# A change to a kernel

A Trainium2 kernel in Tile. Each change is traced through the code before it is run; then its result is given, and at the end why.

## The inputs

From the reference program:

~~~python
D_MODEL = 1024
BATCH = 1
SEQ = 512
DEPTH = 2
GRID_W = 64
CTX_LEN = 256
EPS = 1e-6
NA_HEADS = 8
NA_HEAD_DIM = 64
NA_WIDTH = NA_HEADS * NA_HEAD_DIM
NA_WIN_R = 8
NA_WIN_C = 16
NA_QBLOCK_C = 16
NA_KBAND_C = NA_QBLOCK_C + NA_WIN_C
POOL_WINDOWS = (2, 4, 8, 16)
POOL_GROUP = 128
POOL_WIDTH = POOL_GROUP * len(POOL_WINDOWS)
MLA_HEADS = 8
MLA_NOPE = 64
MLA_ROPE = 32
MLA_V = 64
MLA_Q_RANK = 512
MLA_KV_RANK = 256
MLA_QBLOCK = 128
ROPE_BASE = 10000.0
N_BRANCH = 3
BRANCH_W = 512
D_FF = 2816
CONV_W = 3
IN_SIZES = (NA_WIDTH, NA_WIDTH, NA_WIDTH, POOL_WIDTH, MLA_Q_RANK, MLA_KV_RANK, MLA_ROPE, N_BRANCH * D_MODEL)
IN_COLS = 3 * NA_WIDTH + POOL_WIDTH + MLA_Q_RANK + MLA_KV_RANK + MLA_ROPE + N_BRANCH * D_MODEL
kernel_name = 'hybrid_dit_na_pool_mla_block'
_drawn_inputs = setup_inputs
def setup_inputs(seed: int = 0) -> dict:
    key = jax.random.key(seed)
    ks = jax.random.split(key, 24)
    f32 = jnp.float32
    def nrm(k, shape, s):
        return jax.random.normal(k, shape, f32) * s
    def gain(k, n):
        return 1.0 + 0.05 * jax.random.normal(k, (DEPTH, n), f32)
    return {
        'x': nrm(ks[0], (BATCH, SEQ, D_MODEL), 1.0),
        'c': nrm(ks[1], (BATCH, D_MODEL), 1.0),
        'ctx': nrm(ks[2], (BATCH, CTX_LEN, D_MODEL), 1.0),
        'c_ctx': nrm(ks[3], (D_MODEL,), 1.0),
        'w_ada': nrm(ks[4], (DEPTH, D_MODEL, 6 * D_MODEL), 0.5 * D_MODEL ** -0.5),
        'b_ada': nrm(ks[5], (DEPTH, 6 * D_MODEL), 0.02),
        'norm_pre1': gain(ks[6], D_MODEL),
        'norm_post1': gain(ks[7], D_MODEL),
        'norm_pre2': gain(ks[8], D_MODEL),
        'norm_post2': gain(ks[9], D_MODEL),
        'w_in': nrm(ks[10], (DEPTH, D_MODEL, IN_COLS), D_MODEL ** -0.5),
        'na_rpb': nrm(ks[11], (DEPTH, NA_HEADS, 2 * NA_WIN_R - 1, 2 * NA_WIN_C - 1), 0.1),
        'pool_w': nrm(ks[12], (DEPTH, len(POOL_WINDOWS), POOL_GROUP, POOL_GROUP), POOL_GROUP ** -0.5),
        'pool_scale': 1.0 + 0.1 * jax.random.normal(ks[13], (DEPTH, POOL_WIDTH), f32),
        'mla_q_norm': gain(ks[14], MLA_Q_RANK),
        'w_uq': nrm(ks[15], (DEPTH, MLA_Q_RANK, MLA_HEADS * (MLA_NOPE + MLA_ROPE)), MLA_Q_RANK ** -0.5),
        'mla_kv_norm': gain(ks[16], MLA_KV_RANK),
        'w_ukv': nrm(ks[17], (DEPTH, MLA_KV_RANK, MLA_HEADS * (MLA_NOPE + MLA_V)), MLA_KV_RANK ** -0.5),
        'w_branch': nrm(ks[18], (DEPTH, N_BRANCH, BRANCH_W, D_MODEL), BRANCH_W ** -0.5),
        'w_o': nrm(ks[19], (DEPTH, D_MODEL, D_MODEL), D_MODEL ** -0.5),
        'w_up': nrm(ks[20], (DEPTH, D_MODEL, 2 * D_FF), D_MODEL ** -0.5),
        'conv_w': nrm(ks[21], (DEPTH, CONV_W, 2 * D_FF), CONV_W ** -0.5),
        'conv_b': nrm(ks[22], (DEPTH, 2 * D_FF), 0.02),
        'w_down': nrm(ks[23], (DEPTH, D_FF, D_MODEL), D_FF ** -0.5),
    }
def setup_inputs(seed=0):
    import zlib
    import numpy as np
    out = dict(_drawn_inputs(seed))
    spreads = {}
    factors = {'norm_post1': 2.743,
     'norm_post2': 2.789,
     'na_rpb': 8.0,
     'mla_q_norm': 8.0,
     'mla_kv_norm': 8.0,
     'conv_b': 5.55}
    for name, (base, spread) in spreads.items():
        noise = np.random.default_rng([zlib.crc32(name.encode()), seed]).standard_normal(out[name].shape)
        drawn = base * np.exp(spread * noise) if base else spread * noise
        out[name] = jnp.asarray(drawn.astype(out[name].dtype))
    for name, factor in factors.items():
        out[name] = (out[name] * factor).astype(out[name].dtype)
    return out
~~~

## The kernel

This version passes the check below. Parts that the changes do not touch are left out, as marked.

~~~python
import math
from contextlib import ExitStack
import concourse.bass as bass
import concourse.tile as tile
from concourse import mybir
from concourse.masks import make_identity
F32 = mybir.dt.float32
F32R = mybir.dt.float32r
AF = mybir.ActivationFunctionType
ALU = mybir.AluOpType
AX = mybir.AxisListType
PSUM = bass.MemoryType.PSUM
DRAM = bass.MemoryType.DRAM
D = 1024
KD = 8
SX = 512
SC = 256
NL = 2
EPS = 1e-6
FF = 2816
NFT = FF // 128
NEG = -1.0e30
ATT_SCALE = 96 ** -0.5
W_Q, W_K, W_V, W_U, W_CQ, W_CKV, W_KR, W_G = 0, 4, 8, 12, 16, 20, 22, 23
NWIN = 47
BIAS_OF_BLOCK = (0, 1, 1, 2)
BAND0 = (0, 8, 24, 32)
class Sched:
    def __init__(self):
        self.t = 0.0
    def run(self, gens):
        live = [[p, n, 0.0, g, None] for n, (p, g) in enumerate(gens)]
        while live:
            best = None
            for u in live:
                if u[4] is not None:
                    if not u[4]():
                        continue
                    u[4], u[2] = None, max(u[2], self.t)
                key = (max(u[2], self.t), u[0], u[1])
                if best is None or key < best[0]:
                    best = (key, u)
            u = best[1]
            self.t = max(self.t, u[2])
            try:
                w = next(u[3])
            except StopIteration:
                live.remove(u)
                continue
            if callable(w):
                u[4] = w
            else:
                u[2] = self.t + w
def body(tc, I, out):
    nc = tc.nc
    es = ExitStack()
    sch = Sched()
    def mm(out, lhsT, rhs, start, stop):
        n = 1
        for d in rhs.shape[1:]:
            n *= d
        sch.t += max(n, 256) * 0.4167 + 2.5 if rhs.dtype == F32R else max(n, 256) * 1.67
        nc.tensor.matmul(out=out, lhsT=lhsT, rhs=rhs, start=start, stop=stop)
    def tr(out, in_):
        sch.t += 109
        nc.tensor.transpose(out=out, in_=in_, identity=ident)
    const = es.enter_context(tc.tile_pool(name="const", bufs=1))
    dram = es.enter_context(tc.tile_pool(name="dram", bufs=1, space=DRAM))
    wp = es.enter_context(tc.tile_pool(name="wp", bufs=1))
    sm = es.enter_context(tc.tile_pool(name="sm", bufs=8))
    ad = es.enter_context(tc.tile_pool(name="ad", bufs=1))
    psum = {}
    pes = [ExitStack()]
    def psum_pools(name, nmm, n1):
        pes[0].close()
        pes[0] = ExitStack()
        psum["mm"] = pes[0].enter_context(tc.tile_pool(name="mm" + name, bufs=nmm, space=PSUM, reuse_waits="tile"))
        if n1:
            psum["p1"] = pes[0].enter_context(tc.tile_pool(name="p1" + name, bufs=n1, space=PSUM, reuse_waits="tile"))
    class _P:
        def __init__(self, k):
            self.k = k
        def tile(self, *a, **kw):
            return psum[self.k].tile(*a, **kw)
# ... lines 85 to 88 left out
    ident = const.tile([128, 128], F32, name="ident")
    make_identity(nc, ident)
    ones = const.tile([128, 128], F32, name="ones")
    nc.vector.memset(ones, 1.0)
    sel = const.tile([128, 4], F32, name="sel")
# ... lines 94 to 96 left out
    mhalf = const.tile([128, 8], F32, name="mhalf")
    nc.vector.memset(mhalf, -0.5)
    epst = const.tile([128, 1], F32, name="epst")
    nc.vector.memset(epst, EPS)
    ropet = const.tile([128, 768], F32, name="ropet")
    nc.sync.dma_start(out=ropet, in_=I["ropet"])
    xs = [dram.tile([SX, D], F32, name=f"xs{i}") for i in range(3)]
    cs = [dram.tile([SC, D], F32, name=f"cs{i}") for i in range(2)]
    moda = [dram.tile([2, 6 * D], F32, name=f"moda{i}") for i in range(NL)]
    accd = [dram.tile([8, 128, 768], F32, name=f"accd{i}") for i in range(NL)]
    gated = [dram.tile([8, 128, 768], F32, name=f"gated{i}") for i in range(NL)]
    cnt = {"lo": 0}
    def split(src, n, hi, lo, eng=None, scale=None):
        if scale is not None:
            nc.scalar.activation(out=hi, in_=src, func=AF.Copy, scale=scale)
            nc.vector.scalar_tensor_tensor(out=lo, in0=src, scalar=scale, in1=hi.bitcast(F32),
                                           op0=ALU.mult, op1=ALU.subtract)
            return
        nc.scalar.copy(out=hi, in_=src)
        cnt["lo"] += 1
        e = eng or (nc.gpsimd if cnt["lo"] % 3 == 0 else nc.vector)
        e.tensor_sub(out=lo, in0=src, in1=hi.bitcast(F32))
    class W:
        def __init__(self, src, shape, scale=None):
            self.src, self.shape, self.scale = src, shape, scale
            self.raw = self.w = None
            self.n = 1
            for s_ in shape:
                self.n *= s_
        def dma(self):
            if self.raw is None:
                self.raw = wp.tile([128, 1024], F32, tag="raw", bufs=3, name="raw")
                nc.sync.dma_start(out=self.raw[:, :self.n], in_=self.src)
        def prep(self):
            if self.w is None:
                self.dma()
                n = self.n
                hi = wp.tile([128, 1024], F32R, tag="whl", bufs=4, name="whi")
                lo = wp.tile([128, 1024], F32R, tag="whl", bufs=4, name="wlo")
# ... lines 136 to 141 left out
            return self.w
    def dense(tasks):
        ws = []
        for w, _ in tasks:
            if w is not None and w not in ws:
                ws.append(w)
        pos = {id(w): n for n, w in enumerate(ws)}
        def ahead(n):
            for m in range(n, min(n + 2, len(ws))):
                ws[m].dma()
            if n < len(ws):
                ws[n].prep()
        ahead(0)
        seen = set()
        for w, g in tasks:
            if w is not None:
                w.prep()
                if id(w) not in seen:
                    seen.add(id(w))
                    bg()
                    ahead(pos[id(w)] + 1)
            yield from g(w.w if w is not None else None)
    def parts(T):
        return [(0, SX), (SX, T)] if T > SX else [(0, T)]
    def mm3(ps, w, mov, nk, T):
        (wh, wl), (mh, ml) = w, mov
        n = 0
        for k in range(nk):
            for ww, mv in ((wh, ml), (wh, mh), (wl, mh)):
                for a, b in parts(T):
                    mm(out=ps[:, a:b], lhsT=ww[:, k, :], rhs=mv[:, k, a:b], start=n == 0, stop=n == 3 * nk - 1)
                n += 1
            if k < nk - 1:
                yield 0
    def evac(ps, hi, lo, scale=None):
        if scale is None:
            nc.scalar.copy(out=hi, in_=ps)
            nc.vector.tensor_sub(out=lo, in0=ps, in1=hi.bitcast(F32))
        else:
            nc.scalar.activation(out=hi, in_=ps, func=AF.Copy if isinstance(scale, float) else AF.Identity, scale=scale)
            nc.vector.scalar_tensor_tensor(out=lo, in0=ps, scalar=scale, in1=hi.bitcast(F32),
                                           op0=ALU.mult, op1=ALU.subtract)
    def rstd_of(ss, n):
        r = sm.tile([128, 1], F32, tag="rstd", name="rstd")
        nc.gpsimd.tensor_scalar(out=r, in0=ss, scalar1=1.0 / n, scalar2=EPS, op0=ALU.mult, op1=ALU.add)
        nc.gpsimd.tensor_tensor(out=r, in0=r, in1=mhalf[:, 0:1], op=ALU.pow)
        return r
    st = const.tile([128, 8, 2], F32, name="st")
    tch = sm.tile([128, 16], F32, tag="tch", bufs=2, name="tch")
    cin = sm.tile([128, 16], F32, tag="cin", bufs=1, name="cin")
    nc.sync.dma_start(out=cin, in_=I["c2"])
    nc.scalar.activation(out=tch, in_=cin, func=AF.Tanh, scale=0.5)
    nc.vector.scalar_tensor_tensor(out=tch, in0=tch, scalar=1.0, in1=cin, op0=ALU.add, op1=ALU.mult)
    nc.vector.tensor_scalar_mul(out=st.rearrange("p k s -> p (k s)"), in0=tch, scalar1=0.5)
    def ada_chunk(l, ch, on_pe, both=True):
# ... lines 197 to 199 left out
        if on_pe:
            ps = ps1.tile([128, 512], F32, tag="p1", name="adaps")
        else:
            accs = [ad.tile([128, 512], F32, tag="adacc", bufs=2, name="adacc") for _ in range(ns)]
        for q in range(4):
            raw = wp.tile([128, 1024], F32, tag="raw", bufs=3, name="rawa")
            nc.sync.dma_start(out=raw, in_=I["w_ada"][l, ch, q])
            for kk in range(2):
# ... lines 208 to 211 left out
                else:
                    for s in range(ns):
# ... lines 214 to 216 left out
                        else:
                            nc.vector.scalar_tensor_tensor(out=accs[s], in0=w, scalar=sc, in1=accs[s],
                                                           op0=ALU.mult, op1=ALU.add)
            if q < 3:
                yield
        if not on_pe:
            ps = ps1.tile([128, 512], F32, tag="p1", name="adaps")
# ... lines 224 to 226 left out
        bt = ad.tile([2, 512], F32, tag="adab", bufs=1, name="adab")
        nc.sync.dma_start(out=bt, in_=I["b_ada2"][l, :, cols])
        rt = ad.tile([2, 512], F32, tag="adar", bufs=1, name="adar")
        nc.vector.tensor_add(out=rt, in0=ps[0:2, :], in1=bt)
        if gain is not None:
            gt = ad.tile([2, 512], F32, tag="adag", bufs=1, name="adag")
            nc.sync.dma_start(out=gt, in_=I[gain][l, :, half * 512:(half + 1) * 512])
            add = 1.0 if sec in (1, 4) else 0.0
            nc.vector.scalar_tensor_tensor(out=rt, in0=rt, scalar=add, in1=gt, op0=ALU.add, op1=ALU.mult)
        nc.sync.dma_start(out=moda[l][0:ns, cols], in_=rt[0:ns])
        yield
    def ada_all(items):
        for l, ch, both in items:
            yield from ada_chunk(l, ch, False, both)
    bgq = {"gen": None, "every": 1, "n": 0}
    def bg():
        if bgq["gen"] is None:
            return
        bgq["n"] += 1
        if bgq["n"] % bgq["every"] == 0:
            if next(bgq["gen"], "end") == "end":
                bgq["gen"] = None
    def bg_flush():
        if bgq["gen"] is not None:
            for _ in bgq["gen"]:
                pass
            bgq["gen"] = None
    def bg_start(items, every):
        bg_flush()
        bgq.update(gen=ada_all(items), every=every, n=0)
    def load_mod(l, sec, s, pool, tag):
        t = pool.tile([128, D], F32, tag=tag, name="modt")
        nc.sync.dma_start(out=t, in_=moda[l][s:s + 1, sec * D:(sec + 1) * D].to_broadcast([128, D]))
        return t
    def norm_to_h(xt, A, B, pool, hhi, hlo, tt, lat=8000.0):
        ss = sm.tile([128, 1], F32, tag="ss", name="ss")
        t = pool.tile([128, D], F32, tag="ht", bufs=2, name="ht")
        nc.scalar.activation(out=t, in_=xt, func=AF.Square, accum_out=ss)
        r = rstd_of(ss, D)
        nc.vector.scalar_tensor_tensor(out=t, in0=xt, scalar=r, in1=A, op0=ALU.mult, op1=ALU.mult)
        nc.gpsimd.tensor_add(out=t, in0=t, in1=B)
        yield lat
        for g in range(2):
            ps = ps1.tile([128, 512], F32, tag="p1", name="hps")
# ... lines 271 to 274 left out
    def softmax_tail(P, n, s):
        r = sm.tile([128, 1], F32, tag="rs", name="rs")
        nc.vector.reciprocal(out=r, in_=s)
        nc.vector.tensor_scalar_mul(out=P[:, :n], in0=P[:, :n], scalar1=r)
    def transpose_n(P, n):
        ps = ps1.tile([128, 512], F32, tag="p1", name="tps")
        for i in range(n):
            tr(ps[:, i * 128:(i + 1) * 128], P[:, i * 128:(i + 1) * 128])
        return ps
    def post_norm(yt, xt, G, pool):
        ss = sm.tile([128, 1], F32, tag="ss", name="ss")
        t = pool.tile([128, D], F32, tag="ht", bufs=2, name="pt")
        nc.scalar.activation(out=t, in_=yt, func=AF.Square, accum_out=ss)
        r = rstd_of(ss, D)
        nc.vector.scalar_tensor_tensor(out=t, in0=yt, scalar=r, in1=G, op0=ALU.mult, op1=ALU.mult)
        nc.vector.tensor_add(out=xt, in0=xt, in1=t)
    for ch in (2, 3, 0, 1):
        for _ in ada_chunk(0, ch, True):
            pass
    def chain_all(gens):
        for g in gens:
            yield from g
    def first2(w0, w1, mov, T, dst):
        ws = (w0.prep(), w1.prep())
        for _ in ws:
            dst.append(pmm.tile([128, 1024], F32, tag="mm", name="f2ps"))
# ... lines 301 to 313 left out
    def token_chain(g, tt):
        yield from g
        tokens.append(tt)
    SIDES = ("left", "right")
    hes = ExitStack()
    hp = hes.enter_context(tc.tile_pool(name="hp0", bufs=1, side="left", reuse_waits="tile"))
    hhi = hp.tile([128, KD, 768], F32R, tag="hhi", name="hhi")
    hlo = hp.tile([128, KD, 768], F32R, tag="hlo", name="hlo")
    psum_pools("h", 3, 2)
    f2 = []
    with tc.tile_pool(name="pre0", bufs=2, side="right", reuse_waits="tile") as pre:
        def pre_stream():
            for s in range(2):
                A = load_mod(0, 1, s, pre, "A")
                B = load_mod(0, 0, s, pre, "B")
                for i in range((4, 2)[s]):
                    xt = pre.tile([128, D], F32, tag="xt", bufs=3, name="xt")
                    nc.sync.dma_start(out=xt, in_=(I["x"], I["ctx"])[s][i * 128:(i + 1) * 128, :])
                    yield from token_chain(norm_to_h(xt, A, B, pre, hhi, hlo, 4 * s + i, 3000.0), 4 * s + i)
        sch.run([(0, pre_stream()),
                 (1, first2(W(I["w_in"][0, W_U], (8, 128)), W(I["w_in"][0, W_U + 1], (8, 128)), (hhi, hlo), 768, f2))])
    bg_start([(0, ch, True) for ch in range(4, 12)], 1)
    for l in range(NL):
        last = l == NL - 1
        TA = 768
        TQ = SX if last else 768
        NTT = TQ // 128
        h = (hhi, hlo)
        sA, sB = SIDES if l == 0 else SIDES[::-1]
        def pool_(st_, name, side, bufs=1):
            return st_.enter_context(tc.tile_pool(name=f"{name}{l}", bufs=bufs, side=side, reuse_waits="tile"))
        def win(i, scale=None):
            return W(I["w_in"][l, i], (8, 128), scale)
        gn = sm.tile([128, 10], F32, tag="gn", bufs=2, name="gn")
# ... lines 348 to 350 left out
        def gate(w, tgt):
            ps = pmm.tile([128, 1024], F32, tag="mm", name="gps")
            yield from mm3(ps, w, h, 8, TQ)
            nc.scalar.activation(out=tgt, in_=ps[:, :TQ], func=AF.Tanh, scale=0.5)
        def branch(w, o, tg):
            ps = pmm.tile([128, 1024], F32, tag="mm", name="mps")
            yield from mm3(ps, w, o, 4, TQ)
            nc.vector.scalar_tensor_tensor(out=tg, in0=tg, scalar=1.0, in1=ps[:, :TQ], op0=ALU.add, op1=ALU.mult)
        OFF = ((16, 0, SX), (16 + SX + 16, SX, SC))
        NP = 16 + SX + 16 + (SC + 16 if not last else 0)
# ... lines 361 to 363 left out
        ophi = pb.tile([128, 4, TQ], F32R, tag="ophi", name="ophi")
        oplo = pb.tile([128, 4, TQ], F32R, tag="oplo", name="oplo")
        pool_d = {}
        def pool_u(g, ps=None):
            def run(w):
                p = ps
                if p is None:
                    p = pmm.tile([128, 1024], F32, tag="mm", name="ups")
                    yield from mm3(p, w, h, 8, TQ)
                u = pb.tile([128, 816], F32, tag="u", bufs=2, name="u")
                nc.gpsimd.memset(u[:, :NP], 0.0)
                for o, t0, n in strs:
                    nc.scalar.copy(out=u[:, o:o + n], in_=p[:, t0:t0 + n])
                s = u
                for step in range(g + 1):
                    s2 = pb.tile([128, 816], F32, tag="s", bufs=2, name="s")
                    nc.gpsimd.memset(s2[:, 0:8], 0.0)
                    nc.gpsimd.memset(s2[:, NP - 8:NP], 0.0)
                    if step == 0:
                        nc.gpsimd.tensor_add(out=s2[:, 8:NP - 8], in0=s[:, 7:NP - 9], in1=s[:, 8:NP - 8])
                    else:
                        q = 1 << (step - 1)
                        nc.gpsimd.tensor_add(out=s2[:, 8:NP - 8], in0=s[:, 8 - q:NP - 8 - q], in1=s[:, 8 + q:NP - 8 + q])
                    s = s2
                ic = pb.tile([128, 768], F32, tag="ic", bufs=2, name="ic")
                nc.sync.dma_start(out=ic, in_=I["icnt"][g:g + 1, :].to_broadcast([128, 768]))
                dd = pb.tile([128, 768], F32, tag="dd", bufs=2, name="dd")
                for o, t0, n in strs:
                    nc.vector.tensor_mul(out=dd[:, t0:t0 + n], in0=s[:, o:o + n], in1=ic[:, t0:t0 + n])
                    nc.vector.tensor_sub(out=dd[:, t0:t0 + n], in0=dd[:, t0:t0 + n], in1=u[:, o:o + n])
                dh = pb.tile([128, 1, TQ], F32R, tag="dh", bufs=4, name="dh")
                dl = pb.tile([128, 1, TQ], F32R, tag="dl", bufs=4, name="dl")
                split(dd[:, :TQ], TQ, dh[:, 0], dl[:, 0], nc.vector)
                pwr = pb.tile([128, 128], F32, tag="pwr", bufs=4, name="pwr")
                nc.sync.dma_start(out=pwr, in_=I["pool_w"][l, g])
                pwh = pb.tile([128, 1, 128], F32R, tag="pwh", bufs=4, name="pwh")
                pwl = pb.tile([128, 1, 128], F32R, tag="pwl", bufs=4, name="pwl")
                split(pwr, 128, pwh[:, 0], pwl[:, 0], nc.vector)
                pool_d[g] = (pwh, pwl), (dh, dl)
            return run
        def pool_mix(g):
            def run(_):
                ps = pmm.tile([128, 1024], F32, tag="mm", name="pwps")
                yield from mm3(ps, *pool_d[g], 1, TQ)
                evac(ps[:, :TQ], ophi[:, g], oplo[:, g], pscale[:, g:g + 1])
            return run
        def blk(t):
            return t.rearrange("p (b r c) -> p b r c", b=8, r=8)
        def rowm(t):
            return t.rearrange("p (r b c) -> p b r c", b=8, r=8)
        def evac_na(ps, hi, lo, T):
            evac(rowm(ps[:, :SX]), blk(hi[:, :SX]), blk(lo[:, :SX]))
            if T > SX:
                evac(ps[:, SX:T], hi[:, SX:T], lo[:, SX:T])
        qkvt = {}
        def na_proj(p, which):
            def run(w):
                T = TQ if which == "q" else TA
                ps = pmm.tile([128, 1024], F32, tag="mm", name=which + "ps")
                yield from mm3(ps, w, h, 8, T)
                if which != "v":
                    hi = na.tile([128, 768], F32R, tag="qkv", bufs=10, name=which + "h")
                    lo = na.tile([128, 768], F32R, tag="qkv", bufs=10, name=which + "l")
                    evac_na(ps, hi, lo, T)
                    qkvt[p, which] = (hi, lo)
                    return
                v = na.tile([128, 768], F32, tag="qkv", bufs=10, name="v")
                nc.scalar.copy(out=blk(v[:, :SX]), in_=rowm(ps[:, :SX]))
                nc.scalar.copy(out=v[:, SX:], in_=ps[:, SX:TA])
                qkvt[p, "v"] = v
            return run
        def na_vt(p):
            def run(_):
                v = qkvt[p, "v"]
                vt = na.tile([128, 10, 128], F32, tag="vt", bufs=2, name="vt")
                srcs = [v[:, 8 * BAND0[j] + 128 * hf:8 * BAND0[j] + 128 * hf + 128] for j in range(4) for hf in range(2)]
                srcs += [v[:, SX + i * 128:SX + (i + 1) * 128] for i in range(2)]
                for i0 in range(0, 10, 4):
                    tp = ps1.tile([128, 512], F32, tag="p1", name="vtps")
                    n = min(4, 10 - i0)
                    for i in range(n):
                        tr(tp[:, i * 128:(i + 1) * 128], srcs[i0 + i])
                    nc.scalar.copy(out=vt[:, i0:i0 + n, :], in_=tp[:, :n * 128].rearrange("p (k c) -> p k c", k=n))
                qkvt[p, "vt"] = vt
                yield 0
# ... lines 449 to 451 left out
        def na_unit(p, e, j):
# ... lines 453 to 456 left out
            if (p, e) not in biast:
                biast[p, e] = na.tile([128, 3, 256], F32, tag="bias", bufs=2, name="bt")
                nc.sync.dma_start(out=biast[p, e], in_=I["rpbg"][l, 2 * p + e])
            if p not in opst:
                opst[p] = ps1.tile([128, 512], F32, tag="p1", name="ops")
                left[p] = 8
            bt, ops = biast[p, e], opst[p]
            S = ps1.tile([128, 512], F32, tag="p1", name="S")
# ... lines 465 to 469 left out
            P = na.tile([128, 512], F32, tag="P", bufs=3, name="P")
            mx = sm.tile([128, 4], F32, tag="mx", name="mx")
            nc.vector.tensor_tensor_reduce(out=P[:, 0:256], in0=S[:, 0:256], in1=bt[:, BIAS_OF_BLOCK[j], :],
                                           op0=ALU.add, op1=ALU.max, accum_out=mx[:, 0:1], scale=1.0, scalar=NEG)
            nc.vector.reduce_max(out=mx[:, 1:2], in_=S[:, 256:512], axis=AX.X)
            nc.vector.tensor_scalar(out=mx[:, 3:4], in0=mx[:, 0:1], scalar1=mx[:, 1:2], scalar2=-1.0,
                                    op0=ALU.max, op1=ALU.mult)
            sx = sm.tile([128, 3], F32, tag="sx", name="sx")
            nc.scalar.activation(out=P[:, 0:256], in_=P[:, 0:256], func=AF.Exp, bias=mx[:, 3:4], accum_out=sx[:, 0:1])
            nc.scalar.activation(out=P[:, 256:512], in_=S[:, 256:512], func=AF.Exp, bias=mx[:, 3:4], accum_out=sx[:, 1:2])
            nc.vector.tensor_add(out=sx[:, 2:3], in0=sx[:, 0:1], in1=sx[:, 1:2])
            softmax_tail(P, 512, sx[:, 2:3])
            yield 4500.0
            tp = transpose_n(P, 4)
            PT = na.tile([128, 512], F32, tag="PT", bufs=3, name="PT")
# ... lines 485 to 494 left out
        def na_ctx_unit(p, e):
# ... lines 496 to 499 left out
            S = ps1.tile([128, 512], F32, tag="p1", name="Sc")
# ... lines 501 to 504 left out
            mx = sm.tile([128, 4], F32, tag="mx", name="mxc")
            nc.vector.reduce_max(out=mx[:, 0:2], in_=S.rearrange("p (q k) -> p q k", q=2), axis=AX.X)
            nc.vector.tensor_scalar_mul(out=mx[:, 2:4], in0=mx[:, 0:2], scalar1=-1.0)
            P = na.tile([128, 512], F32, tag="P", bufs=3, name="Pc")
            sx = sm.tile([128, 3], F32, tag="sx", name="sxc")
            for qt in range(2):
                sl = slice(qt * 256, (qt + 1) * 256)
                nc.scalar.activation(out=P[:, sl], in_=S[:, sl], func=AF.Exp, bias=mx[:, 2 + qt:3 + qt],
                                     accum_out=sx[:, qt:qt + 1])
                softmax_tail(P[:, sl], 256, sx[:, qt:qt + 1])
            yield 4500.0
            tp = transpose_n(P, 4)
            PT = na.tile([128, 512], F32, tag="PT", bufs=3, name="PTc")
            nc.scalar.copy(out=PT, in_=tp)
            yield 1500.0
            opc = ps1.tile([128, 512], F32, tag="p1", name="opc")
# ... lines 521 to 527 left out
        def pool_gate(d):
            def g(w):
                tgs[d] = pb.tile([128, TQ], F32, tag="tg", bufs=3, name="tg")
                yield from gate(w, tgs[d])
            return g
        def pool_branch(d):
            def m(w):
                yield from branch((w[0][:, d % 2], w[1][:, d % 2]), (ophi, oplo), tgs[d])
                nc.sync.dma_start(out=accd[l][d, :, :TQ], in_=tgs[d])
            return m
        def na_merge(d, pool):
            def g(w):
                tgs[d] = pool.tile([128, TQ], F32, tag="tgn", bufs=2, name="tgn")
                yield from gate(w, tgs[d])
            def m(w):
                ac = pool.tile([128, TQ], F32, tag="ac", bufs=2, name="acn")
                nc.sync.dma_start(out=ac, in_=accd[l][d, :, :TQ])
                yield from branch((w[0][:, d % 2], w[1][:, d % 2]), (nahi, nalo), tgs[d])
                nc.gpsimd.tensor_add(out=ac, in0=ac, in1=tgs[d])
                nc.sync.dma_start(out=accd[l][d, :, :TQ], in_=ac)
            return g, m
        def mla_gate(d):
            def g(w):
                tg = na.tile([128, TQ], F32, tag="tg", bufs=2, name="tg")
                yield from gate(w, tg)
                nc.sync.dma_start(out=gated[l][d, :, :TQ], in_=tg)
            return g
        ready = set()
        def mark(x):
            def run(_):
                ready.add(x)
                return
                yield
            return run
        def qkv_tasks(p):
            return [(win(W_Q + p, 0.125), na_proj(p, "q")), (win(W_V + p), na_proj(p, "v")),
                    (win(W_K + p), na_proj(p, "k")), (None, na_vt(p)), (None, mark(p))]
        def wbr(br):
            return [W(I["w_br"][l, br, d // 2], (2, 4, 128)) if d % 2 == 0 else None for d in range(8)]
        def pairs(ws):
            return [ws[d - d % 2] for d in range(8)]
# ... lines 569 to 575 left out
        for d in range(2, 8):
            tasks += [(wg[d], pool_gate(d)), (wb[d], pool_branch(d))]
        sch.run([(1, dense(tasks))])
        pbe.close()
        psum_pools(f"a{l}", 2, 4)
        nes = ExitStack()
        oap = pool_(nes, "oa", sA)
        nahi = oap.tile([128, 4, TQ], F32R, tag="nahi", name="nahi")
        nalo = oap.tile([128, 4, TQ], F32R, tag="nalo", name="nalo")
# ... lines 585 to 592 left out
        def stream():
            while units:
                p = units[0][0]
                if p not in ready:
                    yield lambda p=p: p in ready
                    continue
                _, u = units.pop(0)
                yield from u()
        tasks = qkv_tasks(0)
        mg = [(win(W_G + 16 + d), mla_gate(d)) for d in range(8)]
        for p, n in ((1, (0, 1, 2)), (2, (3, 4, 5)), (3, (6, 7))):
            tasks += qkv_tasks(p) + [mg[d] for d in n]
        sch.run([(0, stream()), (0, stream()), (0, stream()), (1, dense(tasks))])
        pes2.close()
        mes = ExitStack()
        cqp = pool_(mes, "cq", sB)
        cqh = cqp.tile([128, 4, TQ], F32R, tag="cqh", name="cqh")
        cql = cqp.tile([128, 4, TQ], F32R, tag="cql", name="cql")
        ckh = cqp.tile([128, 2, 768], F32R, tag="ckh", name="ckh")
        ckl = cqp.tile([128, 2, 768], F32R, tag="ckl", name="ckl")
        krt = cqp.tile([128, 768], F32, tag="krt", name="krt")
        ces = ExitStack()
        cr = pool_(ces, "cr", sB)
        def kr_task(w):
            ps = pmm.tile([128, 1024], F32, tag="mm", name="krps")
            yield from mm3(ps, w, h, 8, TA)
            kt2 = cr.tile([128, 768], F32, tag="kt2", bufs=1, name="kt2")
            for ro, rr in ((64, 96), (32, 0)):
                nc.vector.tensor_mul(out=krt[ro:ro + 32], in0=ps[ro:ro + 32, :TA], in1=ropet[ro:ro + 32])
                nc.vector.tensor_mul(out=kt2[ro:ro + 32], in0=ps[rr:rr + 32, :TA], in1=ropet[rr:rr + 32])
                nc.gpsimd.tensor_add(out=krt[ro:ro + 32], in0=krt[ro:ro + 32], in1=kt2[ro:ro + 32])
        cst = {}
        def c_task(key, i, T):
            def run(w):
                ps = pmm.tile([128, 1024], F32, tag="mm", name="cps")
                yield from mm3(ps, w, h, 8, T)
                r = cr.tile([128, T], F32, tag="raw" + key, bufs=4 if key == "q" else 2, name="craw")
                nc.vector.tensor_copy(out=r, in_=ps[:, :T])
                s = cr.tile([128, 768], F32, tag="csq", bufs=2, name="csq")
                nc.scalar.activation(out=s[:, :T], in_=ps[:, :T], func=AF.Square)
                if i:
                    t_ = cr.tile([128, 768], F32, tag="ctot", bufs=2, name="ctot")
                    nc.gpsimd.tensor_add(out=t_[:, :T], in0=cst[key, "t"][:, :T], in1=s[:, :T])
                    s = t_
                cst[key, "t"] = s
                cst[key, i] = r
            return run
        def c_norm1(key, nt, T):
            def run(_):
                nb = T // 128
                tot = cst[key, "t"]
                ps = ps1.tile([128, 512], F32, tag="p1", name="ssps")
                for i in range(nb):
                    mm(out=ps[:, i:i + 1], lhsT=tot[:, i * 128:(i + 1) * 128], rhs=ones[:, 0:1], start=True, stop=True)
                rc = sm.tile([128, 8], F32, tag="rc", bufs=2, name="rc")
                nc.vector.tensor_scalar(out=rc[:, :nb], in0=ps[:, :nb], scalar1=1.0 / (nt * 128), scalar2=EPS,
                                        op0=ALU.mult, op1=ALU.add)
                nc.gpsimd.tensor_tensor(out=rc[:, :nb], in0=rc[:, :nb], in1=mhalf[:, :nb], op=ALU.pow)
                cst[key, "rc"] = rc
                yield 0
            return run
        def c_norm2(key, nt, T, gg, dh, dl):
            def run(_):
                nb = T // 128
                rs = pmm.tile([128, 1024], F32, tag="mm", name="rsps")
                for i in range(nb):
                    rb = cr.tile([128, 128], F32, tag="rb", bufs=3, name="rb")
                    nc.vector.tensor_scalar_mul(out=rb, in0=ones, scalar1=cst[key, "rc"][:, i:i + 1])
                    mm(out=rs[:, i * 128:(i + 1) * 128], lhsT=rb, rhs=ident, start=True, stop=True)
                for i in range(nt):
                    r = cst[key, i]
                    nc.vector.scalar_tensor_tensor(out=r, in0=r, scalar=gg[:, i:i + 1], in1=rs[:, :T],
                                                   op0=ALU.mult, op1=ALU.mult)
                    split(r, T, dh[:, i, :T], dl[:, i, :T])
                yield 0
# ... lines 668 to 675 left out
        tasks += [(win(W_CKV + i), c_task("k", i, TA)) for i in range(2)]
        tasks += [(None, c_norm1("q", 4, TQ)), (win(W_KR), kr_task), (None, c_norm2("q", 4, TQ, qn, cqh, cql)),
                  (None, c_norm1("k", 2, TA))]
        tasks += nmt[:2] + [(None, c_norm2("k", 2, TA, kvn, ckh, ckl))] + nmt[2:]
        sch.run([(1, dense(tasks))])
        ces.close()
        nes.close()
        hes.close()
        psum_pools(f"m{l}", 2, 4)
        aes = ExitStack()
        mp = pool_(aes, "mp", sA)
        omhi = mp.tile([128, 4, TQ], F32R, tag="omhi", name="omhi")
        omlo = mp.tile([128, 4, TQ], F32R, tag="omlo", name="omlo")
        Kt = [[mp.tile([128, 768], F32R, tag=f"K{e}{x}", name=f"K{e}{x}") for x in range(2)] for e in range(2)]
        Qt = [[mp.tile([128, TQ], F32R, tag=f"Q{e}{x}", name=f"Q{e}{x}") for x in range(2)] for e in range(2)]
        KR = ((0, 96), (0, 128))
        for x in range(2):
            nc.gpsimd.memset(Kt[1][x][0:32].bitcast(F32), 0.0)
            nc.gpsimd.memset(Qt[1][x][0:32].bitcast(F32), 0.0)
        for e, ro in ((0, 64), (1, 32)):
            kk = krt[ro:ro + 32]
            nc.scalar.copy(out=Kt[e][0][ro:ro + 32], in_=kk)
            nc.vector.tensor_sub(out=Kt[e][1][ro:ro + 32], in0=kk, in1=Kt[e][0][ro:ro + 32].bitcast(F32))
        ml = pool_(mes, "ml", sB, 2)
        V = ml.tile([128, 6, 8, 128], F32R, tag="V", bufs=1, name="V")
        def v_task(w):
            wvh, wvl = w
            for tt in range(6):
                ps = ps1.tile([128, 512], F32, tag="p1", name="vps")
                n = 0
                for k in range(2):
                    for a, b in ((ckh, wvl), (ckh, wvh), (ckl, wvh)):
                        mm(out=ps, lhsT=a[:, k, tt * 128:(tt + 1) * 128], rhs=b[:, k, :], start=n == 0, stop=n == 5)
                        n += 1
                pv = ps.rearrange("p (h c) -> p h c", h=8)
                evac(pv, V[:, tt, :, 0:64], V[:, tt, :, 64:128])
                yield 0
        uk = {}
        wuk = [W(I["w_uk"][l][:, 512 * i:512 * (i + 1)], (2, 2, 128)) for i in range(2)]
        wuq = [W(I["w_uq"][l, i], (2, 4, 128)) for i in range(4)]
        def k_pair(hd):
            def run(_):
                if hd % 4 == 0:
                    ukh = ml.tile([128, 2, 2, 128], F32R, tag="ukh", bufs=1, name="ukh")
                    ukl = ml.tile([128, 2, 2, 128], F32R, tag="ukl", bufs=1, name="ukl")
                    raw = wp.tile([128, 1024], F32, tag="raw", bufs=3, name="rawuk")
                    nc.sync.dma_start(out=raw[:, :512], in_=I["w_uk"][l][:, 128 * hd:128 * hd + 512])
                    split(raw[:, :512], 512, ukh.rearrange("p a k c -> p (a k c)"), ukl.rearrange("p a k c -> p (a k c)"))
                    uk["w"] = (ukh, ukl)
                ps = pmm.tile([128, 1024], F32, tag="mm", name="kps")
                pi = (hd // 2) % 2
                yield from mm3(ps, (uk["w"][0][:, pi], uk["w"][1][:, pi]), (ckh, ckl), 2, TA)
                rw = slice(0, 64)
                nc.scalar.copy(out=Kt[0][0][rw], in_=ps[rw, :TA])
                nc.vector.tensor_sub(out=Kt[0][1][rw], in0=ps[rw, :TA], in1=Kt[0][0][rw].bitcast(F32))
                uk["odd"] = ml.tile([128, 768], F32, tag="kodd", bufs=1, name="kodd")
                nc.scalar.copy(out=uk["odd"][64:128], in_=ps[64:128, :TA])
            return run
        def q_head(hd):
            def run(w):
                wqh, wql = w
                e = hd % 2
                ps = pmm.tile([128, 1024], F32, tag="mm", name="qps")
                yield from mm3(ps, (wqh[:, e], wql[:, e]), (cqh, cql), 4, TQ)
                rn = slice(64 * e, 64 * e + 64)
                ro, rr = ((64, 96), (32, 0))[e]
                qh, ql = Qt[e]
                t1 = ml.tile([128, TQ], F32, tag="rt", bufs=2, name="rt1")
                t2 = ml.tile([128, TQ], F32, tag="rt", bufs=2, name="rt2")
                nc.scalar.copy(out=t1[ro:ro + 32], in_=ps[ro:ro + 32, :TQ])
                nc.gpsimd.tensor_mul(out=t1[ro:ro + 32], in0=t1[ro:ro + 32], in1=ropet[ro:ro + 32, :TQ])
                nc.vector.tensor_mul(out=t2[ro:ro + 32], in0=ps[rr:rr + 32, :TQ], in1=ropet[rr:rr + 32, :TQ])
                nc.scalar.copy(out=qh[rn, :TQ], in_=ps[rn, :TQ])
                nc.vector.tensor_sub(out=ql[rn, :TQ], in0=ps[rn, :TQ], in1=qh[rn, :TQ].bitcast(F32))
                nc.gpsimd.tensor_add(out=t1[ro:ro + 32], in0=t1[ro:ro + 32], in1=t2[ro:ro + 32])
                nc.scalar.copy(out=qh[ro:ro + 32, :TQ], in_=t1[ro:ro + 32])
                nc.gpsimd.tensor_sub(out=ql[ro:ro + 32, :TQ], in0=t1[ro:ro + 32], in1=qh[ro:ro + 32, :TQ].bitcast(F32))
                if e == 1:
                    k = uk["odd"][64:128]
                    nc.scalar.copy(out=Kt[1][0][64:128], in_=k)
                    nc.gpsimd.tensor_sub(out=Kt[1][1][64:128], in0=k, in1=Kt[1][0][64:128].bitcast(F32))
                hready.add(hd)
            return run
        NQP = 2 if last else 3
        hready = set()
        sdone = {hd: 0 for hd in range(-2, 8)}
        pts = {}
        def mla_pair(hd, qp):
            e = hd % 2
            kr0, kr1 = KR[e]
            wide = qp < 2
            k0, kn = (0, 768) if wide else (SX, 256)
            nkt = kn // 128
            mx = sm.tile([128, 6], F32, tag="mx", name="mxm")
            Ps, Ss = [], []
            for q2 in range(2):
                qs = slice(qp * 256 + q2 * 128, qp * 256 + (q2 + 1) * 128)
                if wide or q2 == 0:
                    S = pmm.tile([128, 1024], F32, tag="mm", name="S")
                Ss.append(S if wide else S[:, q2 * 256:])
                for n, (a, b) in enumerate(((0, 1), (0, 0), (1, 0))):
                    for c0, c1 in (((0, SX), (SX, 768)) if wide else ((SX, 768),)):
                        o0 = c0 - k0
                        mm(out=Ss[q2][:, o0:o0 + c1 - c0], lhsT=Qt[e][a][kr0:kr1, qs], rhs=Kt[e][b][kr0:kr1, c0:c1],
                           start=n == 0, stop=n == 2)
                if wide:
                    nc.vector.tensor_reduce(out=mx[:, q2:q2 + 1], in_=S[:, 0:768], axis=AX.X, op=ALU.max, negate=True)
                elif q2:
                    nc.vector.tensor_reduce(out=mx[:, 0:2], in_=S[:, 0:512].rearrange("p (q k) -> p q k", q=2), axis=AX.X,
                                            op=ALU.max, negate=True)
                for z in ((q2,) if wide else (0, 1) if q2 else ()):
                    P = ml.tile([128, 768], F32, tag="P", bufs=4, name="P")
                    Ps.append(P)
                    nc.scalar.activation(out=P[:, :kn], in_=Ss[z][:, :kn], func=AF.Exp, bias=mx[:, z:z + 1],
                                         accum_out=mx[:, 2 + z:3 + z])
                    nc.vector.reciprocal(out=mx[:, 4 + z:5 + z], in_=mx[:, 2 + z:3 + z])
                    nc.gpsimd.tensor_scalar(out=P[:, :kn], in0=P[:, :kn], scalar1=mx[:, 4 + z:5 + z], scalar2=None, op0=ALU.mult)
                if q2 == 0:
                    yield 0
            sdone[hd] += 1
            yield 4000.0
            pth, ptl = [ml.tile([128, 6, 256], F32R, tag=t, bufs=2, name=t) for t in ("pth", "ptl")]
            if wide:
                for q2 in range(2):
                    tp = transpose_n(Ps[q2], 4)
                    tv = tp.rearrange("p (k c) -> p k c", k=4)
                    evac(tv, pth[:, 0:4, q2 * 128:(q2 + 1) * 128], ptl[:, 0:4, q2 * 128:(q2 + 1) * 128])
                    yield 0
            tp = ps1.tile([128, 512], F32, tag="p1", name="tps")
            for i in range(2):
                for q2 in range(2):
                    z = nkt - 2 + i
                    tr(tp[:, (2 * i + q2) * 128:(2 * i + q2 + 1) * 128], Ps[q2][:, z * 128:(z + 1) * 128])
            evac(tp.rearrange("p (k c) -> p k c", k=2), pth[:, nkt - 2:nkt], ptl[:, nkt - 2:nkt])
            yield 1800.0
            rn = slice(64 * e, 64 * e + 64)
            po = ps1.tile([128, 512], F32, tag="p1", name="po")
            n = 0
            for i in range(nkt):
                for t in (pth, ptl):
                    mm(out=po[:, 0:256], lhsT=V[:, k0 // 128 + i, hd, :], rhs=t[:, i, :], start=n == 0, stop=n == 2 * nkt - 1)
                    n += 1
            o1 = ml.tile([128, 256], F32, tag="o1", bufs=1, name="o1")
            nc.scalar.copy(out=o1[0:64], in_=po[64:128, 0:256])
            o2 = ml.tile([128, 256], F32, tag="o2", bufs=1, name="o2")
            nc.vector.tensor_add(out=o2[rn], in0=po[0:64, 0:256], in1=o1[0:64])
            cs_ = slice(qp * 256, qp * 256 + 256)
            nc.scalar.copy(out=omhi[rn, hd // 2, cs_], in_=o2[rn])
            nc.vector.tensor_sub(out=omlo[rn, hd // 2, cs_], in0=o2[rn], in1=omhi[rn, hd // 2, cs_].bitcast(F32))
            yield 0
        units = [(hd, qp) for hd in range(8) for qp in range(NQP)]
        def mstream():
            while units:
                hd = units[0][0]
                if hd not in hready:
                    yield lambda hd=hd: hd in hready
                    continue
                yield from mla_pair(*units.pop(0))
        def kq_tasks():
            ts = [(W(I["w_uv"][l], (2, 512)), v_task)]
            for hd in range(8):
                def hold(_, hd=hd):
                    yield lambda: hd < 2 or sdone[hd - 2] == NQP
                ts.append((None, hold))
                if hd % 2 == 0:
                    ts.append((None, k_pair(hd)))
                ts.append((wuq[hd // 2], q_head(hd)))
            return ts
        sch.run([(1, mstream()), (1, mstream()), (0, dense(kq_tasks()))])
        mes.close()
        psum_pools(f"g{l}", 3, 2)
        hes = ExitStack()
        mt = hes.enter_context(tc.tile_pool(name=f"mt{l}", bufs=1, side=sB, reuse_waits="tile"))
        mhi = mt.tile([128, KD, 768], F32R, tag="mhi", name="mhi")
        mlo = mt.tile([128, KD, 768], F32R, tag="mlo", name="mlo")
        with tc.tile_pool(name=f"mg{l}", bufs=2, side=sB, reuse_waits="tile") as mg_:
            def mla_merge(d):
                def m(w):
                    tg = mg_.tile([128, TQ], F32, tag="tg", bufs=2, name="tgm")
                    nc.sync.dma_start(out=tg, in_=gated[l][d, :, :TQ])
                    ac = mg_.tile([128, TQ], F32, tag="ac", bufs=2, name="acm")
                    nc.sync.dma_start(out=ac, in_=accd[l][d, :, :TQ])
                    yield from branch((w[0][:, d % 2], w[1][:, d % 2]), (omhi, omlo), tg)
                    nc.vector.tensor_add(out=ac, in0=ac, in1=tg)
                    evac(ac, mhi[:, d, :TQ], mlo[:, d, :TQ], 0.5)
                return m
            wb = pairs(wbr(2))
            sch.run([(1, dense([(wb[d], mla_merge(d)) for d in range(8)]))])
        aes.close()
        bg_flush()
        fes = ExitStack()
        fp = pool_(fes, "fp", sB)
        y = fp.tile([128, NTT, D], F32, tag="y", name="y")
        f2 = []
        tokens.clear()
        with tc.tile_pool(name=f"wo{l}", bufs=1, side=sA, reuse_waits="tile") as wo:
            mods = {}
            ydone = set()
            def wo_chain():
                for tt in range(NTT):
                    yield lambda tt=tt: tt in ydone
                    s, i = tt // 4, tt % 4
                    if i == 0:
                        mods.update({q: load_mod(l, q, s, wo, f"m{q}") for q in (2, 4, 3)})
                    src = ((I["x"], I["ctx"]) if l == 0 else (xs[1],))[s]
                    dst = ((xs[0], cs[0]) if l == 0 else (xs[2],))[s]
                    xt = wo.tile([128, D], F32, tag="xt", bufs=2, name="xt")
                    nc.sync.dma_start(out=xt, in_=src[i * 128:(i + 1) * 128, :])
                    post_norm(y[:, tt], xt, mods[2], wo)
                    nc.sync.dma_start(out=dst[i * 128:(i + 1) * 128, :], in_=xt)
                    yield from token_chain(norm_to_h(xt, mods[4], mods[3], wo, mhi, mlo, tt, 9000.0), tt)
            def wo_task():
                for hf in range(2):
                    ws = []
                    for k in range(8):
                        wr = wo.tile([128, 512], F32, tag="wor", bufs=3, name="wor")
                        nc.sync.dma_start(out=wr, in_=I["w_o"][l, k * 128:(k + 1) * 128, hf * 512:(hf + 1) * 512])
                        wh = wo.tile([128, 512], F32R, tag="wohl", bufs=20, name="woh")
                        wl = wo.tile([128, 512], F32R, tag="wohl", bufs=20, name="wol")
                        split(wr, 512, wh, wl)
                        ws.append((wh, wl))
                    for tt in range(NTT):
                        ps = pmm.tile([128, 1024], F32, tag="mm", name="yps")
                        n = 0
                        for k in range(8):
                            for a, b in ((mhi, ws[k][1]), (mhi, ws[k][0]), (mlo, ws[k][0])):
                                mm(out=ps[:, 0:512], lhsT=a[:, k, tt * 128:(tt + 1) * 128], rhs=b,
                                   start=n == 0, stop=n == 23)
                                n += 1
                            yield 0
                        nc.scalar.copy(out=y[:, tt, hf * 512:(hf + 1) * 512], in_=ps[:, 0:512])
                        if hf:
                            ydone.add(tt)
                yield from first2(wu[0], wu[1], (mhi, mlo), TQ, f2)
            wu = [W(I["w_up"][l, n], (8, 128)) for n in range(44)]
            sch.run([(0, wo_chain()), (1, wo_task())])
        h2 = (mhi, mlo)
        if not last:
            bg_start([(1, ch, ch < 4) for ch in (2, 3, 0, 1, 4, 5, 6, 7, 8, 9, 10, 11)], 1)
        groups = [3, 3, 3, 3, 3, 3, 4]
        g_es, c_es = ExitStack(), ExitStack()
        fb = pool_(fes, "fb", sB)
        fg = pool_(g_es, "fg", sA)
        fc = pool_(c_es, "fc", sA)
        y = fp.tile([128, NTT, D], F32, tag="y", name="y2")
        cw = fc.tile([128, 44, 4], F32, tag="cw", name="cw")
        nc.sync.dma_start(out=cw, in_=I["conv"][l])
        cvt, gts = {}, {}
        def up_task(n):
            def run(w):
                if n < 2:
                    ps = f2[n]
                else:
                    ps = pmm.tile([128, 1024], F32, tag="mm", name="ffps")
                    yield from mm3(ps, w, h2, 8, TQ)
                c = cw[:, n]
                t = fc.tile([128, TQ], F32, tag="cv", bufs=4, name="cv")
                nc.scalar.activation(out=t, in_=ps[:, :TQ], func=AF.Identity, scale=c[:, 1:2], bias=c[:, 3:4])
                for a, b in parts(TQ):
                    nc.vector.scalar_tensor_tensor(out=t[:, a + 1:b], in0=ps[:, a:b - 1], scalar=c[:, 0:1],
                                                   in1=t[:, a + 1:b], op0=ALU.mult, op1=ALU.add)
                    nc.vector.scalar_tensor_tensor(out=t[:, a:b - 1], in0=ps[:, a + 1:b], scalar=c[:, 2:3],
                                                   in1=t[:, a:b - 1], op0=ALU.mult, op1=ALU.add)
                cvt[n] = t
                if n % 2 == 0:
                    return
                ta, tb = cvt[n - 1], t
                nc.scalar.activation(out=ta, in_=ta, func=AF.Gelu_apprx_tanh)
                nc.vector.tensor_mul(out=tb, in0=ta, in1=tb)
                gh = fg.tile([128, TQ], F32R, tag="g", bufs=9, name="gh")
                gl = fg.tile([128, TQ], F32R, tag="g", bufs=9, name="gl")
                split(tb, TQ, gh, gl)
                it = n // 2
                wd = []
                for hf in range(2):
                    wr = fb.tile([128, 512], F32, tag="wdr", bufs=2, name="wdr")
                    nc.sync.dma_start(out=wr, in_=I["w_down"][l, it * 128:(it + 1) * 128, hf * 512:(hf + 1) * 512])
                    wh = fb.tile([128, 512], F32R, tag="wdhl", bufs=16, name="wdh")
                    wl = fb.tile([128, 512], F32R, tag="wdhl", bufs=16, name="wdl")
                    split(wr, 512, wh, wl)
                    wd.append((wh, wl))
                gts[it] = (gh, gl, wd)
            return run
        def down(tt, its, first):
            ps = pmm.tile([128, 1024], F32, tag="mm", name="dps")
# ... lines 961 to 973 left out
        def down_task(its, first):
            def run(_):
                for tt in range(NTT):
                    yield from down(tt, its, first)
            return run
# ... lines 979 to 981 left out
        for gi, gs in enumerate(groups):
# ... lines 983 to 988 left out
            pend = its
        sch.run([(1, dense(tasks))])
        c_es.close()
        bg_flush()
        f2n = []
        tokens.clear()
        with tc.tile_pool(name=f"po{l}", bufs=1, side=sA, reuse_waits="tile") as po_:
# ... lines 996 to 998 left out
            def end_down():
                for tt in range(NTT):
                    yield from down(tt, pend, False)
                    ydone.add(tt)
                if not last:
                    yield from first2(wn[0], wn[1], (mhi, mlo), SX, f2n)
            def end_chain():
                pm = {}
                for tt in range(NTT):
# ... lines 1008 to 1015 left out
                    xt = po_.tile([128, D], F32, tag="xt", bufs=2, name="xt")
# ... lines 1017 to 1023 left out
                    yield from token_chain(norm_to_h(xt, pm["A"], pm["B"], po_, mhi, mlo, tt, 9000.0), tt)
            sch.run([(0, end_chain()), (1, end_down())])
        g_es.close()
        fes.close()
# ... lines 1028 to 1033 left out
def _arrays(i):
# ... lines 1035 to 1096 left out
    C = np.concatenate([np.cos(ar), np.cos(ar), np.cos(ac), np.cos(ac)], 0)
    S = np.concatenate([-np.sin(ar), np.sin(ar), -np.sin(ac), np.sin(ac)], 0)
    C = np.concatenate([C, np.ones((32, SC))], 1)
    S = np.concatenate([S, np.zeros((32, SC))], 1)
# ... lines 1101 to 1110 left out
def kernel(**inputs):
# ... lines 1112 to 1115 left out
    arrays, I = {}, {}
    for name, a in _arrays(inputs).items():
        arrays[f"in_{name}"] = a
        I[name] = nc.dram_tensor(f"in_{name}", a.shape, mybir.dt.from_np(a.dtype), kind="ExternalInput").ap()
    out = nc.dram_tensor("out_0", (SX, D), F32, kind="ExternalOutput").ap()
# ... lines 1121 to 1125 left out
~~~

## The check

Each version is built for the chip and then run in the instruction-level simulator with its race detector on. The run must end, and the outputs must be finite and agree with the reference within bounds. A version can fail by a data race, a semaphore race, a deadlock, NaN or inf, wrong values, a read of memory that it has not written, or a refusal by the build. The simulator fills memory that was never written with NaN and refuses most reads of bytes that still belong to an earlier tile. Tile gives a tile its slot at its first write; tiles of one tag take their slots in the order in which the code first writes them, while other ready work may be reordered; a deadlock over slots is found when the kernel is built.

## Change 1, to the kernel above

~~~diff
--- before.py
+++ after.py
@@ -789,7 +789,10 @@
                     nc.scalar.activation(out=P[:, :kn], in_=Ss[z][:, :kn], func=AF.Exp, bias=mx[:, z:z + 1],
                                          accum_out=mx[:, 2 + z:3 + z])
                     nc.vector.reciprocal(out=mx[:, 4 + z:5 + z], in_=mx[:, 2 + z:3 + z])
-                    nc.gpsimd.tensor_scalar(out=P[:, :kn], in0=P[:, :kn], scalar1=mx[:, 4 + z:5 + z], scalar2=None, op0=ALU.mult)
+                    if z:
+                        nc.vector.tensor_scalar_mul(out=P[:, :kn], in0=P[:, :kn], scalar1=mx[:, 5:6])
+                    else:
+                        nc.scalar.mul(out=P[:, :kn], in_=P[:, :kn], mul=mx[:, 4:5])
                 if q2 == 0:
                     yield 0
             sdone[hd] += 1
@@ -841,7 +844,7 @@
                     ts.append((None, k_pair(hd)))
                 ts.append((wuq[hd // 2], q_head(hd)))
             return ts
-        sch.run([(1, mstream()), (1, mstream()), (0, dense(kq_tasks()))])
+        sch.run([(1, mstream()), (1, mstream()), (1, mstream()), (0, dense(kq_tasks()))])
         mes.close()
         psum_pools(f"g{l}", 3, 2)
         hes = ExitStack()
~~~

### Trace

1. Hunk one, in `mla_pair`: the GpSimd scaling of `P[:, :kn]` becomes VectorE `tensor_scalar_mul` with `mx[:, 5:6]` for z = 1 and `nc.scalar.mul` with `mx[:, 4:5]` for z = 0. Hunk two: a third `mstream()`. Tags then shared by three pairs: `mm` (2), `p1` (4), `P` (4), `pth`/`ptl` (2 each), `o1`, `o2` (1), `mx` (8).

2. Scaling operands. The reciprocal writes `mx[:, 4 + z:5 + z]`: column 4 for z = 0, column 5 for z = 1, exactly the columns now read. In the narrow case both z values pass through the loop at `q2 == 1`, with the same columns. P and mx are fp32 in SBUF, at 128 partitions. The Trainium skill's ScalarE page gives an activation's scale as an immediate or a [128,1] pointer, so a per-partition multiply is legal there. That `mul=` takes a tile slice is the builder's matter; no printed line refuses it.

3. Ordering of the scaling. Exp and the z = 0 multiply both run on ScalarE, the multiply in place, with a VectorE reciprocal between them. Tile records P and mx as read and written and emits the waits, so no hand wait vanished with the GpSimd line. Values are unchanged.

4. Does the sixth live P deadlock? Each pair owns two P tiles until its last `tps` transposes; three pairs want six of four slots. A fifth P needs an older pair's transposes, which need a `p1` slot but no `mm` slot and no later P. They can be scheduled ahead of the waiting Exp. A cycle needs the newer pair's `tps` to come before the older pair's in code, since `p1` first writes keep code order.

5. Can `Sched` produce that inversion? Overdue streams tie at the current t and the lower index wins; `dense` has priority 0, so its bursts make several overdue. Layer 0, heads 0 and 1 ready, t = 0: stream 0 issues (0,0) to about 1950, stream 1 (0,1) to about 3900, stream 2 narrow (0,2) to about 4560. `sdone[0]` is 3; `dense` runs k_pair 1950 plus q_head 3900, to about 10410. All are overdue; stream 0, the oldest, transposes first and frees the slots for stream 2's P. No inversion.

6. Layer 0, middle: near t = 42916 stream 0 runs `po` and starts (3,0) while streams 1 and 2 hold four P. Its P wait on stream 1, whose `tps` follow at 46178, before stream 0 wakes at 50178. Around 68208 the P order is stream 2 (one), stream 0 (two), stream 1 (two), stream 2 (one); after the burst stream 0 transposes first, and its tiles already have slots. Later bursts run the same way.

7. Layer 1, NQP = 2, rotates units over streams. Near t = 28880 stream 0 ends (2,1) while stream 2 lacks only its third `tps`; four P are live, so nothing blocks. Near 40278 stream 0 has issued (3,1), whose second P is fifth and waits for stream 2's last transposes. Stream 0 wakes at 44278. Stream 1 finishes (3,0) at 41254, q_head(5) takes 2590 to about 43845, and stream 2 then goes first: its `tps` is issued about 430 before stream 0 wakes. Close, but in the safe order. The last head has no burst behind it.

8. `pth` with three users: at worst the third pair holds three `p1` slots with evacuations awaiting a `pth` slot. The oldest pair's `po` takes the fourth, its matmuls release `pth`, and the evacuations run. At 33422 in layer 1 this happens: stream 0's three `tps`, then stream 1's `po`. It closes.

9. `mm`: a waiting wide S holds one slot until its Exp obtains P. A narrow S stays across `yield 0`; in the runs above only one is half done at a time, leaving a slot for others. `o1` and `o2` are written and consumed within one stretch of code. `mx` needs three of eight slots. PSUM stays 2×2 + 4 = 8 banks; no SBUF tile grows.

10. Head reuse: `hold` still demands `sdone[hd - 2] == NQP`, counted after the S matmuls are issued, so Kt and Qt overwrites follow every reader in code. Outputs go to disjoint `omhi` slices.

11. Weighing: the riskiest new access is the fifth P first write; `tp = transpose_n(Ps[q2], 4)` and the final `tps` of an older pair precede the waiting pair's in the traced order. A slot deadlock is the leading alternative, given the narrow margin in step 7. The forecast is a pass.

Verdict before the run: it passes the check (chance of passing: 68 in 100).

### Result

The version deadlocked.

~~~text
DeadlockException: Deadlock detected!
Tile adab_9227 (needed by I-9228, InstDMACopy from kernel.py::228) is waiting for a slot of tag 'adab' (without tag= or offset=, a tile's tag is its name) of pool 'ad' (bufs=1); all of that tag's slots are held by adab_8790.
Tile adag_9231 (needed by I-9232, InstDMACopy from kernel.py::233) is waiting for a slot of tag 'adag' (without tag= or offset=, a tile's tag is its name) of pool 'ad' (bufs=1); all of that tag's slots are held by adag_8794.
Tile whi_7440 (needed by I-7442, InstTensorCopy from kernel.py::115) is waiting for a slot of tag 'whl' of pool 'wp' (bufs=4); all of that tag's slots are held by whi_5853, whi_6325, wlo_5854, wlo_6326.
Tile raw_7516 (needed by I-7517, InstDMACopy from kernel.py::129) is waiting for a slot of tag 'raw' (without tag= or offset=, a tile's tag is its name) of pool 'wp' (bufs=3); all of that tag's slots are held by raw_7436, raw_7438, raw_7444.
Tile P_6488 (needed by I-6489, InstActivation from kernel.py::789) is waiting for a slot of tag 'P' (without tag= or offset=, a tile's tag is its name) of pool 'ml0' (bufs=4); all of that tag's slots are held by P_6416, P_6440, P_6452, P_6484.
Tile qps_6504 (needed by I-6505, InstMatmult from kernel.py::63) is waiting for a slot of tag 'mm' of pool 'mmm0' (bufs=2); all of that tag's slots are held by S_6476, S_6492.
If the tiles on a line above must be live at the same time, raise bufs= for their tag or give some of them another tag.
  line 1124, in kernel: with tile.TileContext(nc) as tc:
~~~

## Trying a fix

`P_6488` finds all four `P` slots taken; `qps_6504` finds both `mm` slots under `S_6476` and `S_6492`. Recounting layer 0: stream 2 issues half of (3,0) (`P_6416`) and yields; stream 0 issues (3,1) (`P_6440`, `P_6452`); stream 1 issues narrow (3,2) (`S_6476`, `P_6484`, `P_6488`); stream 2 then writes `S_6492`, and `q_head(5)` follows. Both S tiles need Exps whose P tiles have no slot, while every `tps` that frees a P stands after `qps_6504` on TensorE; evidently none got past it. The third `mstream()` caused this. A repair can let each P wait end at an earlier transpose. Two more buffers cost 6 KiB where layer 0 nearly fills SBUF, so admission is counted. `pth`/`ptl` have the same slip and get a count too.

~~~diff
--- before.py
+++ after.py
@@ -760,5 +760,5 @@
         hready = set()
         sdone = {hd: 0 for hd in range(-2, 8)}
-        pts = {}
+        pts = {"P": 0, "T": 0}
         def mla_pair(hd, qp):
             e = hd % 2
@@ -767,4 +767,5 @@
             k0, kn = (0, 768) if wide else (SX, 256)
             nkt = kn // 128
+            pts["P"] += 1
             mx = sm.tile([128, 6], F32, tag="mx", name="mxm")
             Ps, Ss = [], []
@@ -798,4 +799,7 @@
             sdone[hd] += 1
             yield 4000.0
+            while pts["T"] >= 2:
+                yield lambda: pts["T"] < 2
+            pts["T"] += 1
             pth, ptl = [ml.tile([128, 6, 256], F32R, tag=t, bufs=2, name=t) for t in ("pth", "ptl")]
             if wide:
@@ -811,4 +815,5 @@
                     tr(tp[:, (2 * i + q2) * 128:(2 * i + q2 + 1) * 128], Ps[q2][:, z * 128:(z + 1) * 128])
             evac(tp.rearrange("p (k c) -> p k c", k=2), pth[:, nkt - 2:nkt], ptl[:, nkt - 2:nkt])
+            pts["P"] -= 1
             yield 1800.0
             rn = slice(64 * e, 64 * e + 64)
@@ -819,4 +824,5 @@
                     mm(out=po[:, 0:256], lhsT=V[:, k0 // 128 + i, hd, :], rhs=t[:, i, :], start=n == 0, stop=n == 2 * nkt - 1)
                     n += 1
+            pts["T"] -= 1
             o1 = ml.tile([128, 256], F32, tag="o1", bufs=1, name="o1")
             nc.scalar.copy(out=o1[0:64], in_=po[64:128, 0:256])
@@ -833,4 +839,7 @@
                 if hd not in hready:
                     yield lambda hd=hd: hd in hready
+                    continue
+                if pts["P"] >= 2:
+                    yield lambda: pts["P"] < 2
                     continue
                 yield from mla_pair(*units.pop(0))
~~~

At most two pairs stand between first S and last `tps`, so at most four P tiles are live in code order; at most two hold `pth`/`ptl`. Each wait then ends at earlier code, and the third stream can still start while another pair awaits `po`. No tile grows. The remaining risks are a changed interleaving that leaves two narrow S tiles half done in `mm`, or a later fault so far hidden; both look small. A pass is expected. Chance of passing: 84 in 100.

The patched version passed the check.

The pass confirms that the fault is gone with three streams and the changed scaling kept; it was not run on a chip. The patch cures the fault by admission. It gives up the overlap of a third pair's scores while two pairs still hold P tiles. No run had the `pts["P"]` count without the `pts["T"]` count, so the need of the second is unproven. The SBUF shortage given against two more buffers is an estimate that no message shows. The order in which TensorE was blocked is inferred too.

## Why change 1 failed

The rule that decides is that a tile waiting for its first write must be able to get a slot from work that does not itself wait behind that tile. It comes from the fixed `bufs` of each tag, from tiles of one tag being first written in code order and, in this kernel, from `tc.manual_schedule`, which makes TensorE issue its work in the order written.

Each `mla_pair` keeps two `P` tiles until its last transposes. Two streams therefore filled the four slots exactly, and that protected these lines before the change. A third stream makes six.

The message does not show which edge keeps the ready transposes from being placed ahead of the waiting projection.

On a chip. The build stops while the instructions are being ordered, so no program exists and nothing reaches a chip.

The trace in hindsight. Step 6 reached the same order of `P` tiles: "stream 2 (one), stream 0 (two), stream 1 (two), stream 2 (one)". It had stream 0 start (3,0), though; counted through `Sched`, stream 2 starts (3,0) and this order already falls on head 3, as the recount above has it. It closed it with "after the burst stream 0 transposes first, and its tiles already have slots". That burst is a q projection needing an `mm` slot, written before those transposes, and the `mm` slots were not counted at that point.

Step 9 counted "leaving a slot for others". It considered a half-issued narrow S and one waiting wide S, but not a complete narrow S waiting for its second P beside a wide one.

Step 4 assumed that older transposes "can be scheduled ahead of the waiting Exp" and reduced every cycle to an inversion of `p1` order. No printed line guarantees that, and the message names no `p1` tile. Step 11 then placed the narrow margin in layer 1, whereas the failure is in `ml0`. The scaling checks in steps 2 and 3 stand, and the patched version keeps that scaling.

To carry over. When a change adds a concurrent stream over fixed pools, multiply each stream's held tiles and compare with `bufs`. If one tag falls short, count the slots of the other tags held by the waiting producers, including those needed by work written before the release.
